# A change to a kernel

A Trainium2 kernel in raw Bass for eight cores. Each change is traced through the code before it is run; then its result is given, and at the end why.

## The inputs

From the reference program:

~~~python
D_MODEL = 1024
BATCH = 4
SEQ = 4096
DEPTH = 1
N_HEADS_A = 8
HEAD_DIM_A = 64
V_DIM_A = 2 * HEAD_DIM_A
QK_WIDTH_A = N_HEADS_A * 2 * HEAD_DIM_A
WIDTH_A = N_HEADS_A * V_DIM_A
Q_BLOCK = 128
CHUNK = 128
N_GROUPS_B = 8
GROUP_DIM_B = 128
WIDTH_B = N_GROUPS_B * GROUP_DIM_B
SECTION_SIZES = (QK_WIDTH_A, QK_WIDTH_A, WIDTH_A, WIDTH_A, WIDTH_B, WIDTH_B, WIDTH_B, D_MODEL, D_MODEL)
IN_WIDTH = 3 * QK_WIDTH_A + WIDTH_A + 3 * WIDTH_B + 2 * D_MODEL
EPS = 1e-6
SUBLN_EPS = 1e-5
NEG_INF = -1e30
def setup_inputs(seed: int = 0) -> dict:
    key = jax.random.key(seed)
    ks = jax.random.split(key, 20)
    f32 = jnp.float32
    nrm = lambda k, shp, s: jax.random.normal(k, shp, f32) * s
    return {
        "x": jax.random.normal(ks[0], (BATCH, SEQ, D_MODEL), f32),
        "norm_g": 1.0 + nrm(ks[1], (DEPTH, D_MODEL), 0.02),
        "w_in": nrm(ks[2], (DEPTH, D_MODEL, IN_WIDTH), D_MODEL ** -0.5),
        "lam_q1": nrm(ks[3], (DEPTH, HEAD_DIM_A), 0.1),
        "lam_k1": nrm(ks[4], (DEPTH, HEAD_DIM_A), 0.1),
        "lam_q2": nrm(ks[5], (DEPTH, HEAD_DIM_A), 0.1),
        "lam_k2": nrm(ks[6], (DEPTH, HEAD_DIM_A), 0.1),
        "subln_g": 1.0 + nrm(ks[7], (DEPTH, V_DIM_A), 0.02),
        "ln_b_g": 1.0 + nrm(ks[8], (DEPTH, WIDTH_B), 0.02),
        "ln_b_b": nrm(ks[9], (DEPTH, WIDTH_B), 0.02),
        "w_s": nrm(ks[10], (DEPTH, N_GROUPS_B, CHUNK, CHUNK), CHUNK ** -0.5),
        "b_s": 1.0 + nrm(ks[11], (DEPTH, N_GROUPS_B, CHUNK), 0.02),
        "w_a": nrm(ks[12], (DEPTH, WIDTH_A, D_MODEL), WIDTH_A ** -0.5),
        "w_b": nrm(ks[13], (DEPTH, WIDTH_B, D_MODEL), WIDTH_B ** -0.5),
        "w_out": nrm(ks[14], (DEPTH, D_MODEL, D_MODEL), D_MODEL ** -0.5),
        "final_g": 1.0 + nrm(ks[15], (D_MODEL,), 0.02),
    }
~~~

## The kernel

This version passes the check below. Parts that the changes do not touch are left out, as marked.

~~~python
import contextlib
import numpy as np
import ml_dtypes
import concourse.bass as bass
import concourse.mybir as mybir
from concourse.bass_utils import run_bass_kernel_spmd
F32 = mybir.dt.float32
BF16 = mybir.dt.bfloat16
I32 = mybir.dt.int32
AF = mybir.ActivationFunctionType
ALU = mybir.AluOpType
NPBF = ml_dtypes.bfloat16
D = 1024
SEQ = 4096
NB = 32
NOWN = 16
NH = 8
EPS = 1e-6
SUBLN_EPS = 1e-5
LAM_INIT = 0.8 - 0.6 * 1.0
# ... lines 21 to 23 left out
NP = 4
NWB = 4
WINDOW = [2, 3, 5, 9, 16, 16, 16, 16]
C_Q, C_K, C_V, C_ZA, C_U, C_VB, C_ZB, C_GA, C_GB = [i * 1024 for i in range(9)]
NPROJ = 20
HEADS = [7, 6, 5, 4, 3, 2, 1, 0]
GRAIN = [128, 128, 256, 512, 512, 512, 512, 512]
# ... lines 31 to 36 stand in the diff
    for G in range(4):
        s0 = 4 * G
        for j in range(max(0, s0 - (W - 1)), s0 + 4):
            lo = max(s0, j)
# ... lines 41 to 43 left out
            for which in range(2):
                steps.append((G, j, which, (lo - s0) * 128, (hi - s0 + 1) * 128, j - s0 if j >= s0 else -1))
    return steps
def bias_column(h, kind, dj):
    return (h * 3 + kind) * NDJ + dj
NBIAS = 3 * NDJ * NH
# ... lines 50 to 58 left out
        block = 4 * G + -(-b // g) * g // 128 - 1
        kind = 2 if which and i_d >= 0 and a < c0 + 128 else which
        out.append((a, b, bias_column(h, kind, block - j)))
    return out
# ... lines 63 to 69 stand in the diff
    low, high = 0.0, 60.0
    for _ in range(60):
        level = (low + high) / 2
        if sum(max(0.0, (level + x) / 0.216) for x in want) < NQUANTA:
# ... lines 74 to 85 left out
def tiles():
    return [(half, tg, c4) for half in range(2) for tg in range(4) for c4 in range(4)]
def first_units():
    return [u for i in range(4) for u in (i, 8 + i, 12 + i)] + [u for i in range(4, 8) for u in (i, 12 + i)]
def first_schedule():
    done, out = 0, []
    for t in range(NB):
        groups = max(0, (t - 2) // 4)
        ready = 24 * min(groups, 4) + 16 * max(0, groups - 4)
        done = min(done + 6, ready)
        out.append(done)
# ... lines 97 to 104 stand in the diff
            units.append(("ya", n // 2))
    for x in tiles():
        units += [("zb",) + x, ("mix",) + x]
    for br in range(2):
        for x in tiles():
            units += [("y", br) + x, ("g", br) + x]
    units += [("out", hf, s) for s in range(NOWN) for hf in range(2)]
    table = {}
    for k, key in enumerate(units):
# ... lines 114 to 117 left out
def build_nc():
    nc = bass.Bass("TRN2", target_bir_lowering=False)
    def din(name, shape, dt=F32):
        return nc.dram_tensor(name, list(shape), dt, kind="ExternalInput").ap()
    x_d = din("x", [SEQ, D])
    w_in_d = din("w_in", [D, 9 * D])
# ... lines 124 to 142 left out
    es2 = contextlib.ExitStack()
    def sbuf(stack, name, shape, dt):
        return stack.enter_context(nc.sbuf_tensor("sb_" + name, list(shape), dt))
    def semaphore(name):
        return es.enter_context(nc.semaphore(name))
    with es:
        psall = es.enter_context(nc.psum_tensor("psall", [128, 4096], F32))
        def bank(i):
            return psall[:, i * 512:(i + 1) * 512]
        def tbank(i):
            return bank(i).bitcast(BF16)[:, 0:1024].rearrange("p (c t) -> p c t", c=8)
        hT_own = sbuf(es, "hT_own", [128, 8, NOWN * 128], BF16)
        o_n = sbuf(es, "o_n", [128, NOWN, D], BF16)
        ident = sbuf(es, "ident", [128, 128], BF16)
        sgc = sbuf(es, "sgc", [128, 1], F32)
        lamw = sbuf(es, "lamw", [128, 8], F32)
        neglam = sbuf(es, "neglam", [128, 1], F32)
        ss_all = sbuf(es, "ss_all", [128, NOWN * NH], F32)
        rs_all = sbuf(es, "rs_all", [128, NOWN * NH], F32)
        rs_tmp = sbuf(es, "rs_tmp", [128, NOWN * NH], F32)
# ... lines 163 to 170 left out
        with es1:
# ... lines 172 to 186 left out
            P = [sbuf(es1, "P%d" % i, [128, 2, 512], BF16) for i in range(NP)]
# ... lines 188 to 192 left out
            ones = sbuf(es1, "ones", [128, 128], BF16)
            trim = sbuf(es1, "trim", [128, 128], BF16)
            bias = sbuf(es1, "bias", [128, NBIAS], F32)
            lamv = sbuf(es1, "lamv", [128, 4 * 64], F32)
# ... lines 197 to 207 stand in the diff
        fgb = c3[:].rearrange("p g t -> p (g t)")
        s_const = semaphore("s_const")
        s_mask_c = semaphore("s_mask_c")
        s_bias = semaphore("s_bias")
# ... lines 212 to 215 left out
        s_wh = [semaphore("s_wh%d" % i) for i in range(NWB)]
# ... lines 217 to 232 left out
        s_proj = semaphore("s_proj")
        s_pev = semaphore("s_pev")
# ... lines 235 to 241 left out
        s_rs = semaphore("s_rs")
        s_full = [semaphore("s_full%d" % i) for i in range(8)]
        s_empty = [semaphore("s_empty%d" % i) for i in range(8)]
        s_wsb = semaphore("s_wsb")
# ... lines 246 to 251 stand in the diff
        s_fsq = semaphore("s_fsq")
        s_fms = semaphore("s_fms")
        s_frt = semaphore("s_frt")
        s_fo2 = semaphore("s_fo2")
        STEPS = [(p, st) for p in range(NH) for st in head_steps(HEADS[p])]
        DONE = [d for p in range(NH) for d in quanta_of(p)]
        FIRST = [sum(1 for p, _ in STEPS if p < q) for q in range(NH + 1)]
        NSTEPS = len(STEPS)
        MASKED = [sum(1 for _, s in STEPS[:n] if s[5] >= 0 and not s[2]) for n in range(NSTEPS + 1)]
        PVS = [sum(1 for _, s in STEPS[:n] if s[5] < 0 or s[2] or s[4] - s[3] > 128) for n in range(NSTEPS + 1)]
        def group_of(n):
            return 4 * STEPS[n][0] + STEPS[n][1][0]
        LAST_IN = {}
        for n, (p, (G, j, which, c0, c1, i_d)) in enumerate(STEPS):
            for i in range(c0 // 128, c1 // 128):
                for m in range(2):
# ... lines 268 to 280 stand in the diff
            return (hT_own, bi) if bi < NOWN else (hT_oth, bi - NOWN)
        def oreg(i, m):
# ... lines 283 to 288 stand in the diff
            b, used = USE[key]
            eng.wait_ge(s_full[b], used + 1)
# ... lines 291 to 296 stand in the diff
            else:
                br, n = divmod(a - 32, 32)
                emptied(eng, ("y", br) + tiles()[n])
        def ht_done(eng, t):
            if t % 2 == 0:
                eng.wait_ge(s_hta, t // 2 + 1)
            else:
                eng.wait_ge(s_htd, t // 2 + 1)
        def sp_program():
            e = nc.sync
            for t in range(NB):
                if t == 1:
                    e.dma_start(out=ident[:], in_=ident_d[:, :]).then_inc(s_const, 16)
                    e.dma_start(out=sgc[:], in_=sgc_d[:, :]).then_inc(s_const, 16)
# ... lines 311 to 323 left out
            full(e, ("ya", NOWN - 1))
            for s in range(8):
                e.dma_start(out=xr[s], in_=x_d[s * 128:(s + 1) * 128, :]).then_inc(s_xr[s], 16)
            e.wait_ge(s_unit, 32)
            e.dma_start(out=fgb, in_=fg_d[:].partition_broadcast(128)).then_inc(s_fg, 16)
            full(e, ("y", 0, 1, 3, 3))
            for s in range(8, NOWN):
                e.dma_start(out=xr[s], in_=x_d[s * 128:(s + 1) * 128, :]).then_inc(s_xr[s], 16)
            for s in range(NOWN):
                for hf in range(2):
                    e.wait_ge(s_fo2, 2 * s + hf + 1)
                    e.dma_start(out=out_d[s * 128:(s + 1) * 128, hf * 512:(hf + 1) * 512],
                                in_=xr[s][:, hf * 512:(hf + 1) * 512]).then_inc(s_out, 16)
            e.wait_ge(s_out, 16 * 2 * NOWN)
        def pool_program():
# ... lines 339 to 342 left out
            def pair_weights(pp):
                hp = HEADS[2 * pp] // 2
                for wt, c0, s_w in ((wK, C_K, 0), (wQ, C_Q, 1), (wV, C_V, 2)):
                    e.dma_start(out=wt[pp % 2][:], in_=w_in_d[:, c0 + hp * 256:c0 + (hp + 1) * 256].rearrange(
                        "(dc p) c -> p dc c", p=128)).then_inc(s_wqkv[pp % 2][s_w], 16)
            def gate_weights(n, ch):
                src, c0 = WSRC[n]
                e.dma_start(out=WB[n % NWB][:, :, ch * 256:(ch + 1) * 256],
                            in_=src[:, c0 + ch * 256:c0 + (ch + 1) * 256].rearrange(
                                "(dc p) c -> p dc c", p=128)).then_inc(s_wh[n % NWB], 16)
# ... lines 353 to 357 left out
            pair_weights(1)
            e.wait_ge(s_mask_c, 16)
            step_weights = 0
            for n, (p, (G, j, which, c0, c1, i_d)) in enumerate(STEPS):
# ... lines 362 to 370 stand in the diff
                    e.wait_ge(s_exp, n + 1)
                    blk = P[n % NP][:, :, c0:c0 + 128]
# ... lines 373 to 379 stand in the diff
            e = nc.tensor
            def transposes(t):
                e.wait_ge(s_xs, t + 1)
                if t >= 4:
                    ht_done(e, t - 4)
                for dc in range(8):
                    mm = e.transpose(tbank(t % 4)[:, dc, :], xs[t % 2][:, dc * 128:(dc + 1) * 128], ident[:])
                mm.then_inc(s_tp, 1)
            def quantum(p, k):
                u, q = divmod(k, 8)
                b = 7
                if p == 0:
                    i = u
                    u = FIRST_UNITS[i]
                    b = 4 + i % 4
                    if q == 0 and i >= 4:
                        e.wait_ge(s_pea if i % 2 else s_pev, (i - 4) // 2 + 1)
                    if q == 0:
                        for t in range(4 * (u % 4), 4 * (u % 4) + 4):
# ... lines 399 to 404 stand in the diff
                    e.wait_ge(s_wqkv[wi][{0: 0, 8: 1, 12: 2}[u]], 16 * (p // 4 + 1))
                if u < 12:
                    wt = wK[wi] if u < 8 else wQ[wi]
                    tg = u if u < 8 else u - 8
                    ht = hT_own if tg < 4 else hT_oth
                    lo = (tg % 4) * 512
                    mm = e.matmul(bank(b), lhsT=wt[:, q, w0:w0 + 128], rhs=ht[:, q, lo:lo + 512],
                                  start=(q == 0), stop=(q == 7))
                else:
                    b4 = q // 2
                    ht, lb = hT_blk((u - 12) * 4 + b4)
                    for dc in range(4 * (q % 2), 4 * (q % 2) + 4):
                        mm = e.matmul(bank(b)[:, b4 * 128:(b4 + 1) * 128], lhsT=ht[:, dc, lb * 128:(lb + 1) * 128],
# ... lines 418 to 423 stand in the diff
                if n == 0:
# ... lines 425 to 431 stand in the diff
                    S = bank(2 * (n % 2) + m)
                    mm = e.matmul(S[:, c0:c1], lhsT=KT[p % 2][64 * m:64 * m + 64, bi * 128:(bi + 1) * 128],
                                  rhs=QT[p % 2][64 * m:64 * m + 64, G * 512 + c0:G * 512 + c1], start=True, stop=True)
                mm.then_inc(s_qk, 1)
            begun = set()
            def pv_block(n, i):
                p, (G, j, which, c0, c1, i_d) = STEPS[n]
                g = 4 * p + G
                for m in range(2):
                    reg, ob = oreg(i, m)
                    first = (g, ob) not in begun
                    begun.add((g, ob))
                    if g and first:
                        e.wait_ge(s_oc[ob], g)
                    mm = e.matmul(reg, lhsT=P[n % NP][:, m, i * 128:(i + 1) * 128], rhs=V[p % 2][:, NOWN * which + j, :],
                                  start=first, stop=False, skip_group_check=True)
                return mm
            def pv(n):
# ... lines 450 to 453 left out
                elif n == FIRST[p]:
                    e.wait_ge(s_vones, 4)
                    e.wait_ge(s_pev, evicted(p, 19))
                if which and i_d >= 0:
                    e.wait_ge(s_mask, MASKED[n])
                    mm = pv_block(n - 1, i_d)
                if PVS[n + 1] > PVS[n]:
                    e.wait_ge(s_exp, n + 1)
                for i in range(c0 // 128, c1 // 128):
                    if which or i != i_d:
                        mm = pv_block(n, i)
                if PVS[n + 1] > PVS[n]:
                    mm.then_inc(s_pv, 1)
            e.wait_ge(s_const, 32)
            sched = first_schedule()
            for t in range(NB):
                transposes(t)
                for k in range(sched[t - 1] if t else 0, sched[t]):
                    quantum(0, k)
            for k in range(sched[-1], NQUANTA):
                quantum(0, k)
            e.wait_ge(s_wsb, 1)
            e.wait_ge(s_pev, NPROJ // 2)
            e.wait_ge(s_pea, NPROJ // 2)
            for hf in range(2):
                mm = e.matmul(bank(4 + hf), lhsT=ones[:], rhs=wsb[:, 4 * hf:4 * hf + 4, :], start=True, stop=True)
            mm.then_inc(s_rw, 1)
            qk(0)
            for n in range(NSTEPS):
                p = STEPS[n][0]
                if n + 1 < NSTEPS:
                    qk(n + 1)
                quanta = range(DONE[n - 1] if n > FIRST[p] else 0, DONE[n])
                late = len(quanta) and quanta[0] % 8 == 0
# ... lines 488 to 494 stand in the diff
                b, used = USE[key]
                if used:
# ... lines 497 to 502 stand in the diff
                for dc in range(8):
                    mm = e.matmul(bank(b), lhsT=wt[:, dc, c4 * 128:(c4 + 1) * 128],
# ... lines 505 to 523 stand in the diff
                channel_major(("u", half, tg, c4), WB[half], hT_own, c4, tg)
                if n % 2:
                    s = n // 2
                    e.wait_ge(s_on, s + 1)
                    b = ready(("ya", s))
                    for cc in range(8):
                        mm = e.transpose(tbank(b)[:, cc, :], o_n[:, s, cc * 128:(cc + 1) * 128], ident[:])
                    mm.then_inc(s_full[b], 1)
            for half, tg, c4 in tiles():
                if tg == 0 and c4 == 0:
                    e.wait_ge(s_wh[2 + half], 64)
                channel_major(("zb", half, tg, c4), WB[2 + half], hT_own, c4, tg)
                e.wait_ge(s_vn, 4 * tg + 4)
                b = ready(("mix", half, tg, c4))
                g = half * 4 + c4
                for i in range(4):
                    mm = e.matmul(bank(b)[:, i * 128:(i + 1) * 128], lhsT=Z[:, 4 * tg + i, g * 128:(g + 1) * 128],
                                  rhs=wsb[:, g, :], start=True, stop=True)
                mm.then_inc(s_full[b], 1)
            for br in range(2):
                srcT = YB if br else YA
                for half, tg, c4 in tiles():
                    wy = 2 * half
                    if tg == 0 and c4 == 0:
                        e.wait_ge(s_wh[wy], 32 * (3 + br))
                        e.wait_ge(s_wh[wy + 1], 32 * (3 + br))
                    if half == 0 and c4 == 0:
                        if br:
                            e.wait_ge(s_unit, 16 + 4 * tg + 4)
                        else:
                            for s in range(4 * tg, 4 * tg + 4):
                                emptied(e, ("ya", s))
                    channel_major(("y", br, half, tg, c4), WB[wy], srcT, c4, tg)
                    channel_major(("g", br, half, tg, c4), WB[wy + 1], hT_own, c4, tg)
            e.wait_ge(s_wh[0], 160)
            e.wait_ge(s_wh[1], 160)
            for s in range(NOWN):
                e.wait_ge(s_unit, 32 + 16 + 4 * (s // 4) + 4)
                for hf in range(2):
                    b = ready(("out", hf, s))
                    for ec in range(8):
                        mm = e.matmul(bank(b), lhsT=MT[:, ec, s * 128:(s + 1) * 128], rhs=WB[hf][:, ec, :],
                                      start=(ec == 0), stop=(ec == 7))
                    mm.then_inc(s_full[b], 1)
        def act_program():
# ... lines 569 to 585 left out
            def proj_evict(i):
                u = FIRST_UNITS[i]
                e.wait_ge(s_proj, i + 1)
                if u < 12:
                    dst = KT if u < 8 else QT
                    lo = u * 512 if u < 8 else (u - 8) * 512
                    ins = e.activation(out=dst[0][:, lo:lo + 512], in_=bank(4 + i % 4), func=AF.Copy)
                else:
                    vg = u - 12
                    ins = e.activation(out=V[0][:, vg * 4:(vg + 1) * 4, 0:128],
                                       in_=bank(4 + i % 4).rearrange("p (b e) -> p b e", b=4), func=AF.Copy)
# ... lines 597 to 599 left out
            for i in range(NB + 4):
# ... lines 601 to 606 left out
                units = sched[i - 4] // 8 if i >= 4 else 0
                for k in range(done, units):
                    if k % 2:
                        proj_evict(k)
                done = units
            for k in range(done, NPROJ):
                if k % 2:
                    proj_evict(k)
# ... lines 615 to 620 stand in the diff
                if n >= NP:
                    e.wait_ge(s_pv, PVS[n - NP + 2])
                S = psall[:, (n % 2) * 1024:(n % 2 + 1) * 1024].rearrange("p (m n) -> p m n", m=2)
                for a, b, col in segments(HEADS[p], step):
# ... lines 625 to 630 stand in the diff
                    c1 = 2 * s + hf
                    e.wait_ge(s_full[b], used + 1)
# ... lines 633 to 644 stand in the diff
                b, used = USE[key]
# ... lines 646 to 652 stand in the diff
                e.activation(out=fst[:, 5 * s + 3:5 * s + 4], in_=fst[:, 5 * s + 2:5 * s + 3], func=AF.Sqrt,
                             scale=1.0 / D, bias=epsc[:, 0:1]).then_inc(s_frt, 1)
            for s in range(NOWN):
                for hf in range(2):
                    emptied(e, ("out", hf, s))
                    if s or hf:
                        e.wait_ge(s_fsq, 2 * s + hf)
                    e.activation(out=junk[:, 0:512], in_=xr[s][:, hf * 512:(hf + 1) * 512], func=AF.Square,
                                 accum_out=fst[:, 5 * s + hf:5 * s + hf + 1]).then_inc(s_fsq, 1)
# ... lines 662 to 664 left out
        def dve_program():
            e = nc.vector
            steps = [0]
            def then_next(ins):
                steps[0] += 1
                ins.then_inc(s_ch, 1)
                e.wait_ge(s_ch, steps[0])
            def rsqrt_magic(xin, yout, tmp):
                then_next(e.tensor_scalar(out=yout.bitcast(I32), in0=xin.bitcast(I32), scalar1=1, scalar2=None,
                                          op0=ALU.arith_shift_right))
                then_next(e.tensor_scalar(out=yout.bitcast(I32), in0=yout.bitcast(I32), scalar1=-1,
                                          scalar2=0x5f3759df, op0=ALU.mult, op1=ALU.add))
                for _ in range(3):
                    then_next(e.tensor_tensor(out=tmp, in0=yout, in1=yout, op=ALU.mult))
                    then_next(e.tensor_tensor(out=tmp, in0=tmp, in1=xin, op=ALU.mult))
                    then_next(e.tensor_scalar(out=tmp, in0=tmp, scalar1=-0.5, scalar2=1.5, op0=ALU.mult, op1=ALU.add))
                    then_next(e.tensor_tensor(out=yout, in0=yout, in1=tmp, op=ALU.mult))
            then_next(e.memset(ss_all[:], 0.0))
            then_next(e.memset(lst[:], 0.0))
            then_next(e.memset(fst[:], 0.0))
            then_next(e.memset(epsc[:], EPS))
            then_next(e.memset(ones[:], 1.0))
            e.wait_ge(s_gbc, 16)
            def mean_square(t):
                c4 = 4 * t
                e.wait_ge(s_sq, t + 1)
                e.tensor_scalar(out=st0[:, c4 + 1:c4 + 2], in0=st0[:, c4:c4 + 1], scalar1=1.0 / D, scalar2=EPS,
                                op0=ALU.mult, op1=ALU.add).then_inc(s_ms, 1)
            def normalize(t):
# ... lines 694 to 699 left out
                e.scalar_tensor_tensor(out=xs[t % 2][:], in0=xt[t % NX][:], scalar=st0[:, c4 + 3:c4 + 4], in1=gbc[:],
                                       op0=ALU.mult, op1=ALU.mult).then_inc(s_xs, 1)
# ... lines 702 to 704 left out
                e.tensor_copy(out=ht[:, :, lb * 128:(lb + 1) * 128], in_=tbank(t % 4)).then_inc(s_htd, 1)
            def proj_evict(p, u):
                b = 7
                e.wait_ge(s_proj, NPROJ * p + u + 1)
# ... lines 709 to 714 stand in the diff
                    e.tensor_copy(out=dst[p % 2][:, lo:lo + 512], in_=bank(b)).then_inc(s_pev, 1)
                else:
                    vg = u - 12
                    e.tensor_copy(out=V[p % 2][:, vg * 4:(vg + 1) * 4, 0:128],
                                  in_=bank(b).rearrange("p (b e) -> p b e", b=4)).then_inc(s_pev, 1)
            def out_copy(g, ob, n):
                e.wait_ge(s_pv, PVS[n + 1])
# ... lines 722 to 727 stand in the diff
                maps = fo[g % 2][:].rearrange("p (i m) e -> p i m e", m=2)
                if k == 0:
                    for ob in range(3):
                        e.wait_ge(s_oc[ob], g + 1)
                    then_next(e.reciprocal(out=rl[:, 0:8], in_=fo[g % 2][:, :, 128]))
                rr = rl[:, 0:8].rearrange("p (i m) -> p i m", m=2)
                o_g = o_n[:, 4 * G:4 * G + 4, h * 128:(h + 1) * 128]
                if k == 1:
                    then_next(e.tensor_scalar(out=rl[:, 8:12], in0=rr[:, :, 1], scalar1=neglam[:, 0:1], scalar2=None,
                                              op0=ALU.mult))
                if k == 2:
                    e.tensor_tensor(out=fin[0][:], in0=maps[:, :, 0, 0:128],
                                    in1=rr[:, :, 0:1].to_broadcast([128, 4, 128]), op=ALU.mult)
                if k == 3:
                    then_next(e.tensor_tensor(out=fin[1][:], in0=maps[:, :, 1, 0:128],
                                              in1=rl[:, 8:12].unsqueeze(2).to_broadcast([128, 4, 128]), op=ALU.mult))
                if k == 4:
                    then_next(e.tensor_tensor(out=o_g, in0=fin[0][:], in1=fin[1][:], op=ALU.add))
                if k == 5:
                    then_next(e.tensor_tensor(out=fin[0][:], in0=o_g, in1=o_g, op=ALU.mult))
                if k == 6:
                    ss = ss_all[:].rearrange("p (s h) -> p s h", h=NH)
                    then_next(e.reduce_sum(out=ss[:, 4 * G:4 * G + 4, h:h + 1], in_=fin[0][:], axis=mybir.AxisListType.X))
            sched = first_schedule()
            done = 0
            for i in range(NB + 4):
# ... lines 754 to 759 left out
                units = sched[i - 4] // 8 if i >= 4 else 0
                for k in range(done, units):
                    if k % 2 == 0:
                        proj_evict(0, k)
                done = units
            for k in range(done, NPROJ):
# ... lines 766 to 769 left out
            e.scalar_tensor_tensor(out=junkp[:, 0:64], in0=lamv[:, 0:64], scalar=1.0, in1=lamv[:, 64:128], op0=ALU.mult,
                                   op1=ALU.mult, accum_out=lamw[:, 0:1]).then_inc(s_lamp, 1)
            e.wait_ge(s_lamp, 1)
            e.scalar_tensor_tensor(out=junkp[:, 0:64], in0=lamv[:, 128:192], scalar=1.0, in1=lamv[:, 192:256],
                                   op0=ALU.mult, op1=ALU.mult, accum_out=lamw[:, 1:2]).then_inc(s_lamp, 1)
            e.wait_ge(s_lame, 1)
# ... lines 776 to 782 stand in the diff
            e.wait_ge(s_rw, 1)
            for g in range(8):
                ins = e.scalar_tensor_tensor(out=c3[:, g, :], in0=bank(4 + g // 4)[:, g % 4 * 128:(g % 4 + 1) * 128],
                                             scalar=lnb[:, g:g + 1], in1=c3[:, g, :], op0=ALU.mult, op1=ALU.add)
            ins.then_inc(s_c3, 1)
            piece = NPIECES
            for n in range(NSTEPS):
                p = STEPS[n][0]
                g = group_of(n)
# ... lines 792 to 797 stand in the diff
                            finalize(g - 1, piece)
                            piece += 1
                        out_copy(g, ob, n)
                if piece < NPIECES:
                    finalize(g - 1, piece)
# ... lines 803 to 815 stand in the diff
            for hf in range(2):
                for s in range(NOWN):
                    c1 = 2 * s + hf
                    emptied(e, ("vb", hf, s))
                    zh = Z[:, s, hf * 512:(hf + 1) * 512]
                    then_next(e.scalar_tensor_tensor(out=junk[:, 0:512], in0=zh, scalar=1.0, in1=zh, op0=ALU.mult,
                                                     op1=ALU.mult, accum_out=lst[:, 32 + c1:33 + c1]))
                    if hf == 0:
                        o_s = o_n[:, s, :].rearrange("p (h e) -> p h e", h=NH)
                        rsb = rs_all[:, s * NH:(s + 1) * NH].unsqueeze(2).to_broadcast([128, NH, 128])
                        e.tensor_tensor(out=o_s, in0=o_s, in1=rsb, op=ALU.mult).then_inc(s_on, 1)
            then_next(e.tensor_tensor(out=mean, in0=s1v[:, :, 0], in1=s1v[:, :, 1], op=ALU.add))
            then_next(e.tensor_scalar(out=mean, in0=mean, scalar1=1.0 / D, scalar2=None, op0=ALU.mult))
            then_next(e.tensor_tensor(out=var, in0=s2v[:, :, 0], in1=s2v[:, :, 1], op=ALU.add))
            then_next(e.tensor_scalar(out=var, in0=var, scalar1=1.0 / D, scalar2=EPS, op0=ALU.mult, op1=ALU.add))
            then_next(e.tensor_tensor(out=tmp, in0=mean, in1=mean, op=ALU.mult))
            then_next(e.tensor_tensor(out=var, in0=var, in1=tmp, op=ALU.subtract))
            rsqrt_magic(var, istd, tmp)
            then_next(e.tensor_tensor(out=tmp, in0=mean, in1=istd, op=ALU.mult))
            then_next(e.tensor_scalar(out=tmp, in0=tmp, scalar1=-1.0, scalar2=None, op0=ALU.mult))
            for s in range(NOWN):
# ... lines 837 to 844 stand in the diff
                e.scalar_tensor_tensor(out=y_s, in0=tbank(b), scalar=sgc[:, 0:1], in1=y_s, op0=ALU.mult,
                                       op1=ALU.mult).then_inc(s_empty[b], 1)
            for a, (half, tg, c4) in enumerate(tiles()):
                g = half * 4 + c4
# ... lines 849 to 855 stand in the diff
                y_t = YB[:, g, tg * 512:(tg + 1) * 512]
# ... lines 857 to 865 stand in the diff
                    by, usedy = USE[("y", br, half, tg, c4)]
                    m_t = MT[:, half * 4 + c4, tg * 512:(tg + 1) * 512]
# ... lines 868 to 883 stand in the diff
                then_next(e.reciprocal(out=fst[:, 5 * s + 4:5 * s + 5], in_=fst[:, 5 * s + 3:5 * s + 4]))
                for hf in range(2):
                    xh = xr[s][:, hf * 512:(hf + 1) * 512]
                    e.scalar_tensor_tensor(out=xh, in0=xh, scalar=fst[:, 5 * s + 4:5 * s + 5],
                                           in1=fgb[:, hf * 512:(hf + 1) * 512], op0=ALU.mult,
                                           op1=ALU.mult).then_inc(s_fo2, 1)
            e.wait_ge(s_fg, 16)
            for s in range(NOWN + 2):
                if 0 < s <= NOWN:
                    e.wait_ge(s_fsq, 2 * s)
                    e.tensor_tensor(out=fst[:, 5 * s - 3:5 * s - 2], in0=fst[:, 5 * s - 5:5 * s - 4],
                                    in1=fst[:, 5 * s - 4:5 * s - 3], op=ALU.add).then_inc(s_fms, 1)
                if s < NOWN:
                    e.wait_ge(s_xr[s], 16)
                    for hf in range(2):
                        b, used = USE[("out", hf, s)]
                        e.wait_ge(s_full[b], used + 1)
                        xh = xr[s][:, hf * 512:(hf + 1) * 512]
                        e.tensor_tensor(out=xh, in0=xh, in1=bank(b), op=ALU.add).then_inc(s_empty[b], 1)
# ... lines 903 to 905 left out
                elif 2 <= s < NOWN:
# ... lines 907 to 917 left out
def make_in_maps(x, norm_g, w_in, lam_q1, lam_k1, lam_q2, lam_k2, subln_g, ln_b_g, ln_b_b, w_s, b_s, w_a, w_b, w_out,
# ... lines 919 to 927 left out
    sgc = np.ascontiguousarray(np.asarray(subln_g, f32)[0].reshape(128, 1))
# ... lines 929 to 936 left out
    slopes = 2.0 ** (-(np.arange(NH) + 1.0))
    in_maps = []
    for c in range(8):
# ... lines 940 to 944 left out
        for h in range(NH):
# ... lines 946 to 951 left out
        in_maps.append({
            "x": xb, "w_in": w_in0, "w_a": w_a0, "w_b": w_b0, "w_out": w_out0, "norm_g": ng, "final_g": fg,
            "subln_col": sgc, "ln_g_col": lng, "ln_b_col": lnb, "lam4": lam4, "w_sT": wst, "b_s": bs, "ident": ident,
# ... lines 955 to 967 left out
def kernel(**inputs):
    nc = build_nc()
    in_maps = make_in_maps(**inputs)
    res = run_bass_kernel_spmd(nc, in_maps, core_ids=list(range(8)))
    return assemble(res.results)
~~~

## The check

Each version is built for the chip and then run in the instruction-level simulator with its race detector on. The run must end, and the outputs must be finite and agree with the reference within bounds. A version can fail by a data race, a semaphore race, a deadlock, NaN or inf, wrong values, a read of memory that it has not written, or a refusal by the build. The simulator fills memory that was never written with NaN and refuses most reads of bytes that still belong to an earlier tile.

## Change 1, to the kernel above

~~~diff
--- before.py
+++ after.py
@@ -31,6 +31,9 @@
 NDJ = 16
 SPAN = {128: 127, 256: 383, 512: 895}
 NQUANTA = 8 * NPROJ
+NZ = 18
+ZSTEP = 4
+LAST_UNITS = [4, 5, 6, 7] + list(range(16, 20)) + list(range(4)) + list(range(8, 16))
 def head_steps(h):
     W = WINDOW[h]
     steps = []
@@ -63,7 +66,7 @@
 def quanta_of(p):
     steps = head_steps(HEADS[p])
     if p + 1 == NH:
-        return [0] * len(steps)
+        return [min(8 * NZ, ZSTEP * n) for n in range(len(steps))]
     pe = [0.67 * (s[4] - s[3]) / 512 for s in steps]
     act = [sum(0.18 + 0.00167 * (b - a) for a, b, _ in segments(HEADS[p], s)) for s in steps]
     want = [act[min(n + 1, len(steps) - 1)] - pe[n] for n in range(len(steps))]
@@ -97,8 +100,8 @@
     return out
 def psum_uses():
     order, filled = [0, 1, 2, 3, 7, 4, 5, 6], [0] * 8
-    units = [("vb", hf, s) for hf in range(2) for s in range(NOWN)]
-    units += [("za",) + x for x in tiles()]
+    units = [("za",) + x for x in tiles()[NZ:]]
+    units += [("vb", hf, s) for hf in range(2) for s in range(NOWN)]
     for n, x in enumerate(tiles()):
         units.append(("u",) + x)
         if n % 2:
@@ -197,11 +200,12 @@
             junkp = sbuf(es1, "junkp", [128, 64], F32)
         with es2:
             WB = [sbuf(es2, "wh%d" % i, [128, 8, 512], BF16) for i in range(NWB)]
+            YA = sbuf(es2, "YA", [128, 8, NOWN * 128], BF16)
             Z = sbuf(es2, "Z", [128, NOWN, D], BF16)
-            YA = sbuf(es2, "YA", [128, 8, NOWN * 128], BF16)
             YB = sbuf(es2, "YB", [128, 8, NOWN * 128], BF16)
-            tA = [sbuf(es2, "tA%d" % i, [128, 512], BF16) for i in range(2)]
-            tB = [sbuf(es2, "tB%d" % i, [128, 512], BF16) for i in range(2)]
+            tT = sbuf(es2, "tT", [128, 2, 512], F32)
+        tA = [tT[:, 0, :].bitcast(BF16)[:, i * 512:(i + 1) * 512] for i in range(2)]
+        tB = [tT[:, 1, :].bitcast(BF16)[:, i * 512:(i + 1) * 512] for i in range(2)]
         MT = Z[:].rearrange("p s d -> p (s d)").rearrange("p (c t) -> p c t", c=8)
         xr = [o_n[:].rearrange("p s d -> p (s d)").bitcast(F32)[:, i * D:(i + 1) * D] for i in range(8)]
         xr += [YA[:].rearrange("p c t -> p (c t)").bitcast(F32)[:, i * D:(i + 1) * D] for i in range(8)]
@@ -246,6 +250,9 @@
         s_rw = semaphore("s_rw")
         s_c3 = semaphore("s_c3")
         s_vbs = semaphore("s_vbs")
+        s_za = semaphore("s_za")
+        s_zt = semaphore("s_zt")
+        s_ze = semaphore("s_ze")
         s_on = semaphore("s_on")
         s_vn = semaphore("s_vn")
         s_unit = semaphore("s_unit")
@@ -268,13 +275,13 @@
                     ob = (2 * i + m) // 3
                     LAST_IN[4 * p + G, ob] = n
         USE = psum_uses()
-        WSRC = [(w_in_d, C_VB), (w_in_d, C_VB + 512), (w_in_d, C_ZA), (w_in_d, C_ZA + 512),
+        WSRC = [(w_in_d, C_ZA), (w_in_d, C_ZA + 512), (w_in_d, C_VB), (w_in_d, C_VB + 512),
                 (w_in_d, C_U), (w_in_d, C_U + 512), (w_in_d, C_ZB), (w_in_d, C_ZB + 512),
                 (w_a_d, 0), (w_in_d, C_GA), (w_a_d, 512), (w_in_d, C_GA + 512),
                 (w_b_d, 0), (w_in_d, C_GB), (w_b_d, 512), (w_in_d, C_GB + 512),
                 (w_out_d, 0), (w_out_d, 512)]
-        LAST_OF = [("vb", hf, NOWN - 1) for hf in range(2)]
-        LAST_OF += [(job, half, 3, 3) for job in ("za", "u", "zb") for half in range(2)]
+        LAST_OF = [("za", half, 3, 3) for half in range(2)] + [("vb", hf, NOWN - 1) for hf in range(2)]
+        LAST_OF += [(job, half, 3, 3) for job in ("u", "zb") for half in range(2)]
         LAST_OF += [("g", br, half, 3, 3) for br in range(2) for half in range(2)]
         JOB_OF = [0, 1, 2, 3, 4, 5, 6, 7, 8, 8, 9, 9, 10, 10, 11, 11, 12, 12]
         def hT_blk(bi):
@@ -283,6 +290,7 @@
             r = 2 * i + m
             return psall[:, (4 + r // 3) * 512 + (r % 3) * VW:(4 + r // 3) * 512 + (r % 3 + 1) * VW], r // 3
         FIRST_UNITS = first_units()
+        ZLOAD = min(n for n in range(FIRST[NH - 2], FIRST[NH - 1]) if DONE[n] >= 64)
         def evicted(p, u):
             return NPROJ // 2 + NPROJ * (p - 1) + u + 1
         def full(eng, key):
@@ -291,6 +299,11 @@
         def emptied(eng, key):
             b, used = USE[key]
             eng.wait_ge(s_empty[b], used + 1)
+        def za_used(eng, k):
+            if k < NZ:
+                eng.wait_ge(s_ze, k + 1)
+            else:
+                emptied(eng, ("za",) + tiles()[k])
         def gate_read(eng, a):
             if a < 32:
                 eng.wait_ge(s_unit, a + 1)
@@ -362,9 +375,9 @@
                 if n == FIRST[p] and p in (2, 4):
                     e.wait_ge(s_proj, NPROJ * p)
                     pair_weights(p // 2 + 1)
-                if p == NH - 1 and step_weights < 8:
+                if n > ZLOAD and step_weights < 8:
                     if step_weights == 0:
-                        e.wait_ge(s_proj, NPROJ * NH)
+                        e.wait_ge(s_proj, NPROJ * (NH - 1) + 8)
                     gate_weights(step_weights // 2, step_weights % 2)
                     step_weights += 1
                 if i_d >= 0 and not which:
@@ -373,7 +386,10 @@
                     e.tensor_tensor(out=blk, in0=blk, in1=trim[:, :].unsqueeze(1).to_broadcast([128, 2, 128]),
                                     op=ALU.mult).then_inc(s_mask, 1)
             for n in range(NWB, len(WSRC)):
-                full(e, LAST_OF[JOB_OF[n - NWB]])
+                if n == NWB:
+                    e.wait_ge(s_za, 16)
+                else:
+                    full(e, LAST_OF[JOB_OF[n - NWB]])
                 for ch in range(2):
                     gate_weights(n, ch)
         def pe_program():
@@ -399,6 +415,8 @@
                             ht_done(e, t + NOWN * (4 <= u < 8 or u >= 16))
                 elif q == 0:
                     e.wait_ge(s_pev, evicted(p, u) - 1)
+                if p == NH - 1:
+                    u = LAST_UNITS[u]
                 w0 = HEADS[p] % 2 * 128
                 wi = p // 2 % 2
                 if q == 0 and p % 2 == 0 and u in (0, 8, 12):
@@ -418,6 +436,21 @@
                                       rhs=wV[wi][:, dc, w0:w0 + 128], start=(dc == 0), stop=(dc == 7))
                 if q == 7:
                     mm.then_inc(s_proj, 1)
+            def za_quantum(k):
+                i, dc = divmod(k, 8)
+                half, tg, c4 = tiles()[i]
+                if dc == 0:
+                    if i == 0:
+                        e.wait_ge(s_pev, evicted(NH - 1, NPROJ - 1))
+                        e.wait_ge(s_wh[0], 32)
+                    else:
+                        e.wait_ge(s_ze, i)
+                    if i == 16:
+                        e.wait_ge(s_wh[1], 32)
+                mm = e.matmul(bank(7), lhsT=WB[half][:, dc, c4 * 128:(c4 + 1) * 128],
+                              rhs=hT_own[:, dc, tg * 512:(tg + 1) * 512], start=(dc == 0), stop=(dc == 7))
+                if dc == 7:
+                    mm.then_inc(s_za, 1)
             def qk(n):
                 p, (G, j, which, c0, c1, i_d) = STEPS[n]
                 bi = NOWN * which + j
@@ -425,7 +458,7 @@
                     e.wait_ge(s_pev, NPROJ // 2)
                     e.wait_ge(s_pea, NPROJ // 2)
                 elif n == FIRST[p]:
-                    e.wait_ge(s_pev, evicted(p, 11))
+                    e.wait_ge(s_pev, evicted(p, 19 if p == NH - 1 else 11))
                 if n >= 2:
                     e.wait_ge(s_exp, n - 1)
                 for m in range(2):
@@ -488,7 +521,10 @@
                 if late:
                     pv(n)
                 for k in quanta:
-                    quantum(p + 1, k)
+                    if p + 1 < NH:
+                        quantum(p + 1, k)
+                    else:
+                        za_quantum(k)
                 if not late:
                     pv(n)
             def ready(key):
@@ -497,6 +533,8 @@
                     e.wait_ge(s_empty[b], used)
                 elif 4 <= b < 7:
                     e.wait_ge(s_oc[b - 4], 4 * NH)
+                elif b == 7:
+                    e.wait_ge(s_ze, NZ)
                 return b
             def channel_major(key, wt, srcT, c4, tg):
                 b = ready(key)
@@ -505,19 +543,16 @@
                                   rhs=srcT[:, dc, tg * 512:(tg + 1) * 512], start=(dc == 0), stop=(dc == 7))
                 mm.then_inc(s_full[b], 1)
             e.wait_ge(s_exp, NSTEPS)
-            e.wait_ge(s_pev, evicted(NH - 1, NPROJ - 1))
+            for half, tg, c4 in tiles()[NZ:]:
+                channel_major(("za", half, tg, c4), WB[half], hT_own, c4, tg)
             for hf in range(2):
-                e.wait_ge(s_wh[hf], 32)
+                e.wait_ge(s_wh[2 + hf], 32)
                 for s in range(NOWN):
                     b = ready(("vb", hf, s))
                     for dc in range(8):
-                        mm = e.matmul(bank(b), lhsT=hT_own[:, dc, s * 128:(s + 1) * 128], rhs=WB[hf][:, dc, :],
+                        mm = e.matmul(bank(b), lhsT=hT_own[:, dc, s * 128:(s + 1) * 128], rhs=WB[2 + hf][:, dc, :],
                                       start=(dc == 0), stop=(dc == 7))
                     mm.then_inc(s_full[b], 1)
-            for half, tg, c4 in tiles():
-                if tg == 0 and c4 == 0:
-                    e.wait_ge(s_wh[2 + half], 32)
-                channel_major(("za", half, tg, c4), WB[2 + half], hT_own, c4, tg)
             for n, (half, tg, c4) in enumerate(tiles()):
                 if tg == 0 and c4 == 0:
                     e.wait_ge(s_wh[half], 64)
@@ -615,6 +650,16 @@
             e.wait_ge(s_htd, NOWN)
             e.wait_ge(s_lamp, 2)
             e.activation(out=lamw[:, 2:4], in_=lamw[:, 0:2], func=AF.Exp).then_inc(s_lame, 1)
+            def za_tanh(k):
+                if k < NZ:
+                    b = 7
+                    e.wait_ge(s_za, k + 1)
+                else:
+                    b, used = USE[("za",) + tiles()[k]]
+                    e.wait_ge(s_full[b], used + 1)
+                if k >= 2:
+                    za_used(e, k - 2)
+                e.activation(out=tT[:, k % 2, :], in_=bank(b), func=AF.Tanh, scale=0.5).then_inc(s_zt, 1)
             e.wait_ge(s_bias, 16)
             for n, (p, step) in enumerate(STEPS):
                 e.wait_ge(s_qk, n + 1)
@@ -625,6 +670,13 @@
                     ex = e.activation(out=P[n % NP][:, :, a:b], in_=S[:, :, a:b], func=AF.Exp, scale=0.125,
                                       bias=bias[:, col:col + 1])
                 ex.then_inc(s_exp, 1)
+                if n > FIRST[NH - 1]:
+                    for k in range((DONE[n - 2] if n - 2 >= FIRST[NH - 1] else 0) // 8, DONE[n - 1] // 8):
+                        za_tanh(k)
+            for k in range(DONE[NSTEPS - 2] // 8, NZ):
+                za_tanh(k)
+            for k in range(NZ, 32):
+                za_tanh(k)
             for hf in range(2):
                 for s in range(NOWN):
                     b, used = USE[("vb", hf, s)]
@@ -633,12 +685,12 @@
                     e.activation(out=Z[:, s, hf * 512:(hf + 1) * 512], in_=bank(b), func=AF.Gelu_apprx_tanh,
                                  accum_out=lst[:, c1:c1 + 1]).then_inc(s_empty[b], 1)
             e.wait_ge(s_rs, 1)
-            for job, dst, func in (("za", YA, AF.Silu), ("u", YB, AF.Gelu_apprx_tanh)):
-                for half, tg, c4 in tiles():
-                    b, used = USE[(job, half, tg, c4)]
-                    e.wait_ge(s_full[b], used + 1)
-                    e.activation(out=dst[:, half * 4 + c4, tg * 512:(tg + 1) * 512], in_=bank(b),
-                                 func=func).then_inc(s_empty[b], 1)
+            for half, tg, c4 in tiles():
+                b, used = USE[("u", half, tg, c4)]
+                e.wait_ge(s_full[b], used + 1)
+                e.activation(out=YB[:, half * 4 + c4, tg * 512:(tg + 1) * 512], in_=bank(b),
+                             func=AF.Gelu_apprx_tanh).then_inc(s_empty[b], 1)
+            za_used(e, 31)
             a = 0
             for key, func in [(("zb",) + x, AF.Silu) for x in tiles()] + [
                     (("g", br) + x, AF.Sigmoid) for br in range(2) for x in tiles()]:
@@ -646,7 +698,7 @@
                 e.wait_ge(s_full[b], used + 1)
                 if a >= 2:
                     gate_read(e, a - 2)
-                e.activation(out=tA[a % 2][:], in_=bank(b), func=func).then_inc(s_empty[b], 1)
+                e.activation(out=tA[a % 2], in_=bank(b), func=func).then_inc(s_empty[b], 1)
                 a += 1
             def final_root(s):
                 e.wait_ge(s_fms, s + 1)
@@ -709,6 +761,8 @@
                 if p == 0:
                     b = 4 + u % 4
                     u = FIRST_UNITS[u]
+                if p == NH - 1:
+                    u = LAST_UNITS[u]
                 if u < 12:
                     dst = KT if u < 8 else QT
                     lo = u * 512 if u < 8 else (u - 8) * 512
@@ -722,6 +776,13 @@
                 k = 2 if ob == 2 else 3
                 e.tensor_copy(out=fo[g % 2][:, 3 * ob:3 * ob + k, :].rearrange("p r e -> p (r e)"),
                               in_=psall[:, (4 + ob) * 512:(4 + ob) * 512 + k * VW]).then_inc(s_oc[ob], 1)
+            def za_gate(k):
+                half, tg, c4 = tiles()[k]
+                b = 7 if k < NZ else USE[("za", half, tg, c4)][0]
+                e.wait_ge(s_zt, k + 1)
+                e.scalar_tensor_tensor(out=YA[:, half * 4 + c4, tg * 512:(tg + 1) * 512], in0=tT[:, k % 2, :], scalar=1.0,
+                                       in1=bank(b), op0=ALU.add, op1=ALU.mult
+                                       ).then_inc(s_ze if k < NZ else s_empty[b], 1)
             NPIECES = 7
             def finalize(g, k):
                 h, G = HEADS[g // 4], g % 4
@@ -776,7 +837,8 @@
             then_next(e.tensor_tensor(out=lamw[:, 4:5], in0=lamw[:, 3:4], in1=lamw[:, 2:3], op=ALU.subtract))
             then_next(e.tensor_scalar(out=neglam[:], in0=lamw[:, 4:5], scalar1=-LAM_INIT, scalar2=None, op0=ALU.add))
             e.wait_ge(s_const, 32)
-            then_next(e.tensor_scalar(out=sgc[:], in0=sgc[:], scalar1=1.0 - LAM_INIT, scalar2=None, op0=ALU.mult))
+            then_next(e.tensor_scalar(out=sgc[:], in0=sgc[:], scalar1=0.5 * (1.0 - LAM_INIT), scalar2=None,
+                                          op0=ALU.mult))
             e.wait_ge(s_c2, 80)
             e.tensor_tensor(out=wsb[:], in0=wst[:], in1=tri01[:, :].unsqueeze(1).to_broadcast([128, 8, 128]),
                             op=ALU.mult).then_inc(s_wsb, 1)
@@ -792,6 +854,9 @@
                 for u in range(DONE[n - 1] // 8 if n > FIRST[p] else 0, DONE[n] // 8):
                     if p + 1 < NH:
                         proj_evict(p + 1, u)
+                if n > FIRST[NH - 1]:
+                    for k in range((DONE[n - 2] if n - 2 >= FIRST[NH - 1] else 0) // 8, DONE[n - 1] // 8):
+                        za_gate(k)
                 for ob in range(3):
                     if LAST_IN[g, ob] == n:
                         while piece < NPIECES:
@@ -803,13 +868,17 @@
                     piece += 1
                 if LAST_IN[g, 2] == n:
                     piece = 0
+            for k in range(DONE[NSTEPS - 2] // 8, NZ):
+                za_gate(k)
             while piece < NPIECES:
                 finalize(NH * 4 - 1, piece)
                 piece += 1
             then_next(e.tensor_scalar(out=ss_all[:], in0=ss_all[:], scalar1=1.0 / 128, scalar2=SUBLN_EPS, op0=ALU.mult,
                                       op1=ALU.add))
             rsqrt_magic(ss_all[:], rs_all[:], rs_tmp[:])
-            e.memset(tB[0][:], 0.0).then_inc(s_rs, 1)
+            e.memset(lamw[:, 5:6], 0.0).then_inc(s_rs, 1)
+            for k in range(NZ, 32):
+                za_gate(k)
             s1v = lst[:, 0:32].rearrange("p (s t) -> p s t", t=2)
             s2v = lst[:, 32:64].rearrange("p (s t) -> p s t", t=2)
             mean, var, istd, tmp = lst[:, 64:80], lst[:, 80:96], lst[:, 96:112], lst[:, 112:128]
@@ -837,8 +906,8 @@
                 e.tensor_scalar(out=Z[:, s, :], in0=Z[:, s, :], scalar1=lst[:, 96 + s:97 + s],
                                 scalar2=lst[:, 112 + s:113 + s], op0=ALU.mult, op1=ALU.add).then_inc(s_vn, 1)
             for s in range(NOWN):
-                if s % 4 == 0:
-                    emptied(e, ("za", 1, s // 4, 3))
+                if s == 0:
+                    za_used(e, 31)
                 b, used = USE[("ya", s)]
                 e.wait_ge(s_full[b], used + 1)
                 y_s = YA[:, :, s * 128:(s + 1) * 128]
@@ -849,7 +918,7 @@
                 b, used = USE[("mix", half, tg, c4)]
                 e.wait_ge(s_full[b], used + 1)
                 c3g = c3[:, g, :].unsqueeze(1).to_broadcast([128, 4, 128])
-                e.scalar_tensor_tensor(out=tB[0][:].rearrange("p (i t) -> p i t", i=4),
+                e.scalar_tensor_tensor(out=tB[0].rearrange("p (i t) -> p i t", i=4),
                                        in0=bank(b).rearrange("p (i t) -> p i t", i=4), scalar=lng[:, g:g + 1],
                                        in1=c3g, op0=ALU.mult, op1=ALU.add).then_inc(s_empty[b], 1)
                 emptied(e, ("mix", half, tg, c4))
@@ -857,9 +926,9 @@
                 emptied(e, ("u", half, tg, c4))
                 if a:
                     e.wait_ge(s_unit, a)
-                then_next(e.tensor_tensor(out=tB[1][:], in0=tB[0][:], in1=y_t, op=ALU.mult))
+                then_next(e.tensor_tensor(out=tB[1], in0=tB[0], in1=y_t, op=ALU.mult))
                 emptied(e, ("zb", half, tg, c4))
-                e.tensor_tensor(out=y_t, in0=tA[a % 2][:], in1=tB[1][:], op=ALU.mult).then_inc(s_unit, 1)
+                e.tensor_tensor(out=y_t, in0=tA[a % 2], in1=tB[1], op=ALU.mult).then_inc(s_unit, 1)
             a = 32
             for br in range(2):
                 for half, tg, c4 in tiles():
@@ -868,16 +937,16 @@
                     e.wait_ge(s_full[by], usedy + 1)
                     emptied(e, ("g", br, half, tg, c4))
                     if br == 0:
-                        e.tensor_tensor(out=m_t, in0=tA[a % 2][:], in1=bank(by), op=ALU.mult).then_inc(s_empty[by], 1)
+                        e.tensor_tensor(out=m_t, in0=tA[a % 2], in1=bank(by), op=ALU.mult).then_inc(s_empty[by], 1)
                     else:
                         n = a - 64
                         if n >= 2:
                             e.wait_ge(s_unit, 32 + n - 1)
-                        e.tensor_tensor(out=tB[n % 2][:], in0=tA[a % 2][:], in1=bank(by), op=ALU.mult
+                        e.tensor_tensor(out=tB[n % 2], in0=tA[a % 2], in1=bank(by), op=ALU.mult
                                         ).then_inc(s_empty[by], 1)
                         e.wait_ge(s_empty[by], usedy + 1)
                         emptied(e, ("y", 0, half, tg, c4))
-                        e.tensor_tensor(out=m_t, in0=tB[n % 2][:], in1=m_t, op=ALU.add).then_inc(s_unit, 1)
+                        e.tensor_tensor(out=m_t, in0=tB[n % 2], in1=m_t, op=ALU.add).then_inc(s_unit, 1)
                     a += 1
             def final_scale(s):
                 e.wait_ge(s_frt, s + 1)
~~~

### Trace

1. The diff in order.
 - `NZ=18`, `ZSTEP=4`, `LAST_UNITS`: a unit order for the last head.
 - `quanta_of`: the last head now gets za quanta.
 - `psum_uses`: za tiles 18..31 come first, then vb.
 - es2: YA moves before Z; `tT` (fp32, 4 KiB) replaces tA/tB, which become bf16 views of it.
 - New semaphores `s_za`, `s_zt`, `s_ze`.
 - `WSRC`/`LAST_OF`: za before vb.
 - `ZLOAD`, `za_used`; Pool loads WB earlier.
 - PE: `LAST_UNITS` remap, `za_quantum` on bank 7, the `qk` wait changed from 11 to 19 for the last head, `ready` for bank 7.
 - ACT: `za_tanh`; the Silu is gone.
 - DVE: remap in `proj_evict`, `za_gate`, halved `sgc`, memset moved to `lamw[:, 5:6]`, waits on `za_used`.

2. Arithmetic. `za_gate` forms (tanh(z/2)+1)·z, which is 2·silu(z). `sgc` is scaled by `0.5 * (1.0 - LAM_INIT)` and multiplies it once at ya. The factor cancels. Operands: one PSUM input on VectorE, fp32 and bf16 in SBUF; legal.

3. Early WB loads. Is anything under WB still wanted? Units 4..7 and 16..19 read blocks 16..31, which is `hT_oth`; the other twelve read `hT_own`. Pool waits `s_proj >= 20*7+8 = 148`, after those eight units. WB is 4 × 8 KiB and `hT_oth`, by its indexing, is 32 KiB; the es1 order is left out. Can Pool block PE here? The wait comes at n > ZLOAD, and unit 7 ends at k = 63 within step ZLOAD, whose masks Pool has already issued. No cycle.

4. Weight rotation. n = 4 reuses WB[0]; `s_za >= 16` means tiles 0..15 (half 0) are done. n = 5 uses ("za",1,3,3), tile 31, present in USE. n = 6, 7 use vb. u waits 64 on `s_wh[half]`, zb waits 64 on `s_wh[2+half]`: two chunks of 16, twice. Correct.

5. za pipeline by hand. The last head is HEADS[7] = 0, W = 2: 8 + 3·10 = 38 steps; relative DONE is 0, 4, 8, ..., 144 at step 36. Unit 0 ends at relative step 2. ACT tanh(0) and DVE gate(0) come at relative step 3. Unit 1 starts at relative step 3 with `quanta[0] = 8`, so `late` is true and pv goes first; it waits `s_ze >= 1`. DVE's gate needs only tanh(0), which needs exp at step 3, whose qk was issued in PE's step 2. A middle unit i repeats this at 2i+3. Unit 17 ends at step 36, and the tail loops from `DONE[NSTEPS-2]//8 = 18` are empty. No deadlock here.

6. Bank 7 sharing. PE waits `s_ze >= i` before the next tile, DVE waits `s_zt`, ACT waits `s_za`. The three accesses to one bank are ordered, so the PSUM_COLLISION error that the Trainium skill's PSUM page describes does not arise. First later use: `ready` waits `s_ze >= 18`. Banks 4..6 wait `s_oc`; banks 0..3 follow `s_exp >= NSTEPS`.

7. Z now lies where YA lay, and ACT's vb writes precede `wait_ge(s_rs, 1)`. Could a finalize still be reading es1 bytes? `za_tanh(20)` waits `za_used(18)`, and gate 18 on DVE follows the finalizes and rsqrt. The vb Gelu follows tanh(31). Ordered.

8. tT reuse. tanh(k) waits gate k-2. The tA writes follow `za_used(e, 31)`; VectorE's queue is strict FIFO by the PSUM page, and gate 30 precedes gate 31 there. tB is DVE's own, with chained waits between. Whether YA (32–64 KiB of es2) and tT (from 128 KiB) cover a live es1 tensor in the last head is decided by left-out lines.

9. The `qk` wait. For n = FIRST[7], `e.wait_ge(s_pev, evicted(p, 19 if p == NH - 1 else 11))` now demands all twenty evictions of the last head. Where is this qk issued? In the loop at n = FIRST[7]-1: `qk(n + 1)` stands before `for k in quanta: quantum(p + 1, k)`. So every quantum of head 7 must be issued by step FIRST[7]-2. With the wait at 11, only 96 of the 160 were needed; the reordered Q units sit at positions 12..15, hence some rise above 11.

10. Does `quanta_of(6)` end one step early? HEADS[6] = 1, W = 3. Group 0 has 4 j's and the others 6, each with two `which`: 8 + 36 = 44 steps. Taking each step as the blocks within the window (the `hi` line is left out), blocks per j are 3,3,2,1 and 1,2,3,3,2,1: 90 in all. With grain 128, act is about 0.394 per block and pe 0.1675, so want sums to about 20.4. The bisection looks for a total of 160 × 0.216 = 34.56, so level is about (34.56 − 20.4)/44 = 0.32, and every term is positive.

11. The last step is j = 15, which = 1, one block: x = 0.394 − 0.1675 = 0.227, share (0.32 + 0.227)/0.216, about 2.5 quanta. The cumulative count before it is about 157.5. Unit 19 ends at k = 159, which then falls in step FIRST[7]-1, after `qk(FIRST[7])`. The lines that turn shares into DONE are left out; the printed `want` covers all steps and the bisection spends 160 over all of them, with no tail reserved. The separate older wait in `pv`, `evicted(p, 19)` at FIRST[p], also fits late V units.

12. Consequence: PE waits for the twentieth `s_pev`; DVE's `proj_evict(7, 19)` waits `s_proj >= 160`; that increment belongs to quantum 159, behind the blocked qk in PE's program. No other engine increments `s_proj`, so the wait never ends unless the unseen rounding completes 160 a step early.

13. Weighing. The za pipeline, the weight rotation and the Z move close. The placement of YA and tT stays open. The qk wait of 19 ahead of the same step's quanta is the fault met first, on every schedule, if DONE follows the printed shares. The forecast is a hang at the start of the last head, with doubt left by the unseen rounding.

Verdict before the run: it deadlocks (chance of passing: 43 in 100).

### Result

The version deadlocked.

~~~text
DeadlockException: Deadlock detected!
simulate(): machine quiescent with 5 timeline(s) still parked — deadlock:
  Core 0: PE waits for DVE, DVE waits for PE.
  Core 0: PE is stuck at I-9110 (EventSemaphore, just before kernel.py:466): s_pev (Sem157) is 149 and must be >= 150. DVE I-16216 (TensorCopy, kernel.py:772) would add 1, but comes 1 instruction after I-16215, where DVE is stuck.
  Core 0: DVE is stuck at I-16215 (EventSemaphore, just before kernel.py:772): s_proj (Sem156) is 159 and must be >= 160. PE I-9125 (Matmult, kernel.py:435) would add 1, but comes 15 instructions after I-9110, where PE is stuck.
  Core 0: ACT is stuck at I-14255 (EventSemaphore, just before kernel.py:670): s_qk (Sem159) is 492 and must be >= 493. PE I-9113 (Matmult, kernel.py:466) would add 1, but comes 3 instructions after I-9110, where PE is stuck; 37 more instructions would add to it.
  Core 0: PL is stuck at I-447 (EventSemaphore, just before kernel.py:386): s_exp (Sem160) is 492 and must be >= 493. ACT I-14258 (Activation, kernel.py:670) would add 1, but comes 3 instructions after I-14255, where ACT is stuck; 37 more instructions would add to it.
  Core 0: SP is stuck at I-108 (EventSemaphore, just before kernel.py:339): s_full4 (Sem172) is 0 and must be >= 12. PE I-9645 (Matmult, kernel.py:542) would add 1, but comes 535 instructions after I-9110, where PE is stuck; 39 more instructions would add to it.
~~~

## Trying a fix

Steps 9 to 12 found this: PE's `s_pev` >= 150 is `evicted(7, 19)` before `qk(492)`, while PE's increment to `s_proj` 160 lies behind it. `qk` reads only K and Q, complete at position 15 of `LAST_UNITS`; the repair must await that eviction. `pv` already guards V with 19.

~~~diff
--- before.py
+++ after.py
@@ -459,5 +459,5 @@
                     e.wait_ge(s_pea, NPROJ // 2)
                 elif n == FIRST[p]:
-                    e.wait_ge(s_pev, evicted(p, 19 if p == NH - 1 else 11))
+                    e.wait_ge(s_pev, evicted(p, 15 if p == NH - 1 else 11))
                 if n >= 2:
                     e.wait_ge(s_exp, n - 1)
~~~

The wait becomes 146, below the 149 already reached, so PE can issue `qk(492)`, then the rest of unit 19, and DVE can reach 150 before `pv` and the first za tile need it. Positions 0 to 15 hold every K and Q unit, so no operand is read early. The za pipeline now runs for the first time. The main risk is `YA` or `tT` lying over an es1 tensor still live in the last head, which left-out lines decide. Chance of passing: 80 in 100.

The patched version passed the check.

The run confirms that 146 is enough for `qk(492)` and that the weights, the za tiles and the early `YA` writes behind it pass in the simulator; the patched version was not run on a chip. The patch cures the fault: K and Q are awaited, and V is left to the printed wait in `pv`. It gives up no part of the change, and the check met no other fault.

## Why change 1 failed

The deciding rule comes from the code: an engine's waits run in program order, so PE cannot wait for a count that only its own later work makes possible. Before the change, position 11 protected these lines: it completed K and Q in the unpermuted order and left the V units to `pv`, behind the quanta.

On a chip (not run) the same cycle would hang: the Trainium skill's page on hangs lists unsatisfiable semaphore waits as a cause.

The trace in hindsight. Steps 9 to 12 decided it, and step 9 found the cause. Step 10 is false in "want sums to about 20.4": `want` uses act of step n + 1, so the sum is about 19.6 and the level about 0.34, not 0.32. Step 11's "about 2.5 quanta" then becomes about 2.6, and its "about 157.5" becomes about 157.4. The conclusion stands. After I-9113 twelve instructions run to I-9125, likely three V quanta of four matmuls.

Step 10's blocks and step 11's rounding rested on left-out lines. The message settles that unit 19 ended behind the wait, and `s_exp` at 492 with 38 increments outstanding agrees with 38 steps. The placement doubt of step 8 is settled for the simulator only, by the patched version passing with those lines unchanged.

To carry over. When a change raises a wait's threshold on an engine that also issues the work feeding that count, find where in its program the last instruction that the new threshold cannot do without stands; a wait ahead of it in program order cannot be met.
